# A change to a kernel

A Trainium2 kernel in raw Bass. Each change is traced through the code before it is run; then its result is given, and at the end why.

## The inputs

From the reference program:

~~~python
D_MODEL = 1024
BATCH = 1
SEQ = 512
DEPTH = 1
CHUNK = 64
A_HEADS = D_MODEL // 128
A_HEAD_DIM = 64
A_LEFT_CHUNKS = 8
A_BAND = A_LEFT_CHUNKS + 1
A_MAX_REL = 128
B_HEADS = D_MODEL // 128
B_Q_LORA = D_MODEL // 4
B_KV_LORA = D_MODEL // 8
B_NOPE = 64
B_ROPE = 32
B_V_DIM = 64
B_QK_DIM = B_NOPE + B_ROPE
ROPE_THETA = 10000.0
Q_BLOCK = 128
A_WIDTH = A_HEADS * A_HEAD_DIM
B_WIDTH = B_HEADS * B_V_DIM
D_MIX = A_WIDTH + B_WIDTH
IN_COLS = 3 * A_WIDTH + B_Q_LORA + B_KV_LORA + B_ROPE
D_FF = ((8 * D_MODEL // 3 + 127) // 128) * 128
EPS = 1e-6
NEG_INF = -1e30
CONV_WIDTH = D_MODEL // 2
RWKV_WIDTH = D_MODEL - CONV_WIDTH
RWKV_HEAD = 64
RWKV_HEADS = RWKV_WIDTH // RWKV_HEAD
CONV_K = 31
DECAY_LORA = 64
A_LORA = 64
GATE_LORA = 160
D_FF_2 = 2816
FFN_CONV_K = 3
N_RWKV_IN = 3 * RWKV_WIDTH + DECAY_LORA + A_LORA + GATE_LORA
N_IN = 2 * CONV_WIDTH + N_RWKV_IN
RMS_EPS = 1e-6
LN_EPS = 1e-5
LNX_EPS = 64e-5
_drawn_inputs = setup_inputs
def setup_inputs(seed=0):
    out = dict(first_inputs(seed))
    for name, value in second_inputs(seed + 1).items():
        if name != "x":
            out[name + "_2"] = value
    return out
def setup_inputs(seed=0):
    import zlib
    import numpy as np
    out = dict(_drawn_inputs(seed))
    spreads = {}
    factors = {'mix_norm': 4.59,
     'a_q_norm': 8.0,
     'a_k_norm': 8.0,
     'b_q_lat_norm': 8.0,
     'b_kv_lat_norm': 7.97,
     'b_q_nope_norm': 8.0,
     'b_q_rope_norm': 8.0,
     'b_k_nope_norm': 8.0,
     'b_k_rope_norm': 8.0,
     'ffn2_norm': 2.696,
     'mix_pre_g_2': 2.737,
     'mix_post_g_2': 3.769,
     'conv_dw_b_2': 7.093,
     'conv_ln_g_2': 15.96,
     'conv_ln_b_2': 37.096,
     'w2_2': 5.873,
     'k_k_2': 39.82,
     'k_a_2': 3.992,
     'lnx_g_2': 18.68,
     'lnx_b_2': 50.85,
     'ffn_pre_g_2': 2.869,
     'ffn_post_g_2': 4.144,
     'ffn_dw_b_2': 7.506}
    for name, (base, spread) in spreads.items():
        noise = np.random.default_rng([zlib.crc32(name.encode()), seed]).standard_normal(out[name].shape)
        drawn = base * np.exp(spread * noise) if base else spread * noise
        out[name] = __import__('jax').numpy.asarray(drawn.astype(out[name].dtype))
    for name, factor in factors.items():
        out[name] = (out[name] * factor).astype(out[name].dtype)
    return out
~~~

## The kernel

This version passes the check below. Parts that the changes do not touch are left out, as marked.

~~~python
from contextlib import ExitStack
import numpy as np
import concourse.bass as bass
from concourse import mybir
P = 128
T = 512
NT = T // P
D = 1024
KD = D // P
DFF = 2816
KF = DFF // P
CH = 64
NC = T // CH
RING = 4
SLAB = KD * P
DOWN_CUT = [(0, 8), (8, 16), (16, 22)]
CONV_K = 31
# ... lines 18 to 25 left out
SLABS = [("gu1", 2 * KF), ("down1", 24), ("in1", 16), ("uq", 2), ("ukv", 1), ("out1", 8),
# ... lines 27 to 33 left out
SLAB_AT, N_SLABS = starts(SLABS)
# ... lines 35 to 83 left out
def build(nc, x_in, slabs, ada_in, vec_in, both_in, block1_in, block2_in, rope_in, relb_in, lora_in, g2b_in,
          y_out):
    ctx = ExitStack()
    with ctx:
        base = -(-nc.sbuf_base // 64) * 64
        cursor = [base]
        def place(name, cols, dt=F32, offset=None):
            if offset is None:
                offset = cursor[0]
                cursor[0] += -(-4 * cols // 32) * 32
            return nc.alloc_sbuf_tensor_at(name, [P, cols], dt, offset=offset)
        def tiles(t, n, w=T):
            return t[:, 0:n * w].rearrange("p (n w) -> p n w", n=n)
        xT_t = place("xT", KD * T)
        h_at = cursor[0]
# ... lines 99 to 112 left out
        tmp = tiles(tmp_t, 6)
        act_hi, act_lo = tiles(acth_t, KF), tiles(actl_t, KF)
        def slot(name, at, n, dt=F32, w=T):
            assert at * T + n * w <= 2 * KF * T, name
            return tiles(place(name, n * w, dt, offset=arena + 4 * T * at), n, w)
# ... lines 118 to 120 left out
        cq_hi, cq_lo = slot("cq_hi", 26, 2, F32R), slot("cq_lo", 28, 2, F32R)
        ckv_hi, ckv_lo = slot("ckv_hi", 30, 1, F32R), slot("ckv_lo", 31, 1, F32R)
        rope, vb, relb = slot("rope", 32, 2), slot("vb", 34, 4), slot("relb", 38, 2)
# ... lines 124 to 140 stand in the diff
        def vec(k, j=0, n=1):
            return vec_t[:, VEC_AT[k] + j:VEC_AT[k] + j + n]
        def const(k):
            for t, at, cols in ((both_t, BOTH_AT, BOTH_COLS), (block1_t, BLOCK1_AT, BLOCK1_COLS),
                                (block2_t, BLOCK2_AT, BLOCK2_COLS)):
                if k in at:
                    return t[:, at[k]:at[k] + dict(cols)[k]]
# ... lines 148 to 152 left out
        n_std, n_rs = small_t[:, 0:4], small_t[:, 4:8]
# ... lines 154 to 156 left out
        rk_rs, d_end, omka = small_t[:, 200:216], small_t[:, 216:232], small_t[:, 232:236]
        sems = {}
        def S(name):
            if name not in sems:
                sems[name] = ctx.enter_context(nc.semaphore(name))
            return sems[name]
        def chunk(m, e, g, c):
            return m[CH * e:CH * e + CH, g, CH * c:CH * c + CH]
# ... lines 165 to 168 left out
        block = ctx.enter_context(nc.Block())
# ... lines 170 to 201 left out
        def _(pe):
            mm = nc.tensor.matmul
# ... lines 204 to 207 left out
            def product(out, n, r, act_h, act_l, ks=range(KD), first=0, start=True, stop=True, wait_k=None):
                pe.wait_ge(S("w_split"), n + 1)
                for i, k in enumerate(ks):
# ... lines 211 to 215 left out
                    last = passes(out, hi, lo, act_h[:, first + k, :], act_l[:, first + k, :], a, b)
# ... lines 217 to 222 left out
            def stat(out, square, mask, start, width):
                for t in range(NT):
                    last = mm(out[:, width * t:width * t + width], square[:, P * t:P * t + P], mask,
                              start=start and t == 0, stop=True, skip_group_check=True)
                return last
            def spread(out, cols, heads):
                w = P // heads
                for t in range(NT):
                    for e in range(heads):
                        c = cols[:, heads * t + e:heads * t + e + 1].to_broadcast([P, w])
                        if heads == 1:
                            last = nc.tensor.transpose(out[:, P * t:P * t + P], c, ident)
                        else:
                            last = mm(out[w * e:w * e + w, P * t:P * t + P], c, ident, start=True, stop=True,
                                      skip_group_check=True)
                return last
# ... lines 239 to 390 left out
            def turn(s):
# ... lines 392 to 394 left out
                for kt in range(s % NT + 1):
                    last = nc.tensor.transpose(bank[3 + s % 2][:, P * kt:P * kt + P], prob[:, s % 3, P * kt:P * kt + P], ident)
                last.then_inc(S("turned"), 1)
            def values(h):
# ... lines 399 to 402 left out
                for kt in range(NT):
                    last = mm(bank[5 + (h // 2) % 2][CH * (h % 2):CH * (h % 2) + CH, P * kt:T],
# ... lines 405 to 431 left out
            def project(m):
                if m >= 4:
                    pe.wait_ge(S("in2_raw"), m - 3 if m <= 18 else 16 + (m - 19) // 2)
                product(bank[m % 4], at + m, (at + m) % RING, h_hi, h_lo, wait_k=after_norm("mixpre") if m == 0 else None)\
                    .then_inc(S("slab_done"), 1)
            made = []
            def made_in(pairs, name, g, half, bk=None, cs=range(NC)):
                out = bank[len(made) % 6]
                if len(made) >= 6:
                    before, value = made[-6]
                    pe.wait_ge(S("rk_" + before), value)
                made.append((name, 2 * half + g + 1))
                for i, (lhs, rhs, skip) in enumerate(pairs):
                    for c in range(NC):
                        if c < skip:
                            continue
                        for e in range(2):
                            r = const("eye64")[CH * e:CH * e + CH, :] if rhs is None else chunk(rhs, e, g, c)
                            last = mm(out[CH * e:CH * e + CH, CH * c:CH * c + CH], chunk(lhs, e, g, c), r,
                                      start=i == 0 and c == 0, stop=i == len(pairs) - 1, skip_group_check=True)
# ... lines 452 to 501 stand in the diff
                    made_in([(mP, mQ, 0)], "q1", g, half)
                    made_in([(mQ, mP, 0)], "p1", g, half)
# ... lines 504 to 510 left out
                for g in range(2):
# ... lines 512 to 515 left out
                    made_in([(mP, mQ, 0)], "q3", g, half)
                for g in range(2):
# ... lines 518 to 523 stand in the diff
                        made_in([(mR, None, 0)], f"rt{lvl}", g, half)
                        made_in([(off, mR, 0)], f"y{lvl}", g, half)
                    for g in range(2):
# ... lines 527 to 532 stand in the diff
                    ready("tq", g, half)
                    made_in([(mMT, tokV, 0)], "x", g, half)
                    made_in([(mR, tokQ, 0)], "w", g, half)
                for g in range(2):
# ... lines 537 to 539 left out
                    made_in([(mW, tokB, 0)], "g", g, half)
                for g in range(2):
# ... lines 542 to 552 stand in the diff
                        for e in range(2):
                            last = mm(bank[6 + g][CH * e:CH * e + CH, CH * c:CH * c + CH], chunk(mG, e, g, c),
                                      chunk(src, e, g, 0 if c == 1 else c), start=True, stop=True, skip_group_check=True)
                        last.then_inc(S(f"rk_step{g}"), 1)
# ... lines 557 to 565 stand in the diff
                    v = 2 * half + g + 1
                    pe.wait_ge(S("rk_dsq"), v)
                    stat(bank[7], tmp[:, g, :], const("head2"), True, 2).then_inc(S("rk_dst"), 1)
# ... lines 569 to 575 stand in the diff
                made.append(("y", 2 * half + g + 1))
                for c in range(NC):
                    for e in range(2):
                        o = out[CH * e:CH * e + CH, CH * c:CH * c + CH]
# ... lines 580 to 586 stand in the diff
            def made_plain(name, lhs, rhs, g, half):
                out = bank[len(made) % 6]
                before, value = made[-6]
# ... lines 590 to 618 stand in the diff
            at = SLAB_AT["up"]
            def up_pair(i, u, wait_k=None):
                for m in range(2):
                    n = 2 * u + m
                    pe.wait_ge(S("taps"), i * 4 + (n + 1))
                    product(bank[n], i * 4 + (at + n), (at + n) % RING, h_hi, h_lo,
                            wait_k=wait_k if m == 0 else None).then_inc(S("slab_done"), 1)
# ... lines 626 to 632 left out
        def _(act):
# ... lines 634 to 701 left out
            def softmax(s):
                h, q = divmod(s, NT)
                L = P * (q + 1)
# ... lines 705 to 709 left out
                src = prob[:, s % 3, 0:L] if h < 8 else bank[s % 3][:, 0:L]
# ... lines 711 to 749 left out
            def raw_in(m):
                act.wait_ge(S("slab_done"), SLAB_AT["in2"] + m + 1)
                if m >= 2:
                    act.wait_ge(S("in2_shifted"), m - 1)
                else:
                    act.wait_ge(S("shift_zero"), 1)
                f(shift[:, m % 2, 4:516], bank[m % 4][:, :], ACT.Copy).then_inc(S("in2_raw"), 1)
            moved = [0]
            def move(name, dst, g, half, n_before, scale=1.0):
                n = MADE * half + n_before
                act.wait_ge(S("rk_mm"), n + 1)
                f(dst[:, g, :], bank[n % 6][:, :], ACT.Copy, scale=scale).then_inc(S("rk_" + name), 1)
            def head_std(stat_name, v, done, eps, scale):
# ... lines 763 to 769 stand in the diff
                        act.wait_ge(S("lora_mm"), 3 * G + i + 1)
                        src = bank[4 + (3 * G + i) % 2][:, :]
# ... lines 772 to 795 stand in the diff
                    move("q1", mQ, g, half, 18 + 2 * g)
                    move("p1", mP, g, half, 18 + 2 * g + 1)
                for g in range(2):
                    act.wait_ge(S("rk_mm"), MADE * half + 22 + 3 * g + 3)
                    move("q2", mQ, g, half, 22 + 3 * g + 1)
                    move("p2", mP, g, half, 22 + 3 * g + 2)
# ... lines 802 to 807 stand in the diff
                        act.wait_ge(S("rk_" + ("r3" if lvl == 1 else "r4")), 2 * half + g + 1)
# ... lines 809 to 814 stand in the diff
                n += 4
                for g in range(2):
# ... lines 817 to 820 left out
                for g in range(2):
                    move("d", mQ, g, half, n + 2 + g)
# ... lines 823 to 851 stand in the diff
            norm_squares("mixpost", mid_a, lambda j: act.wait_ge(S("mid_a"), j + 1))
            norm_squares("ffnpre", xT, lambda j: act.wait_ge(S("norm_lo"), 8 * 5 + j + 1))
            norm_hi("ffnpre")
            with act.Fori(0, KF // 2) as i:
                for u in range(2):
                    act.wait_ge(S("up_product"), i * 2 + (u + 1))
                    for m in range(2):
                        n = 2 * u + m
                        act.wait_ge(S("slab_done"), i * 4 + (SLAB_AT["up"] + n + 1))
                        w2 = vec_t[:, bass.ds(i * 12 + (VEC_AT["ffn_dw_w"] + 3 * n + 2), 1)]
                        b = vec_t[:, bass.ds(i * 4 + (VEC_AT["ffn_dw_b"] + n), 1)]
                        f(tmp[:, n, :], bank[n][:, :], ACT.Identity, bias=b, scale=w2).then_inc(S("tap2"), 1)
                    act.wait_ge(S("taps"), i * 4 + (4 + 2 * u + 1))
                    f(tmp[:, 2 * u, :], tmp[:, 2 * u, :], ACT.Silu).then_inc(S("up_silu"), 1)
            norm_squares("ffnpost", mid_h, lambda j: act.wait_ge(S("mid_h"), j + 1))
        @block.vector
        def _(dve):
            v = nc.vector
            step = [0]
            def link(ins):
                step[0] += 1
                ins.then_inc(S("vector_step"), 1)
                dve.wait_ge(S("vector_step"), step[0])
# ... lines 875 to 956 left out
            def apply(dst, gain, scale=None):
                r = applied[0]
                dve.wait_ge(S("hd_spread"), r + 1)
                ins = v.scalar_tensor_tensor(out=dst, in0=dst, scalar=gain, in1=bank[6 if r % 2 == 0 else 4][:, :],
# ... lines 961 to 1086 left out
            v.memset(tmp_t[:, 2 * T + 516:2 * T + 520], 0.0).then_inc(S("shift_zero"), 1)
            link(v.tensor_scalar(omka, vec("k_a", 0, 4), -1.0, 1.0, ALU.mult, ALU.add))
            def shifted(m, dst, rows_=slice(0, P)):
                raw = shift[:, m % 2, :]
                dve.wait_ge(S("in2_raw"), m + 1)
                link(v.tensor_tensor(dst, raw[rows_, 3:515], raw[rows_, 4:516], ALU.subtract))
                v.scalar_tensor_tensor(out=dst, in0=dst, scalar=vec("mu", m)[rows_, :], in1=raw[rows_, 4:516],
                                       op0=ALU.mult, op1=ALU.add).then_inc(S("in2_shifted"), 1)
            def move(name, half, n_before, g, ins):
                n = MADE * half + n_before
                dve.wait_ge(S("rk_mm"), n + 1)
# ... lines 1098 to 1136 stand in the diff
                    move("p0", half, 8 + 5 * g, g, lambda b: masked(mP, b, "np0", g))
                    dve.wait_ge(S("rk_p0"), n0 + g + 1)
                    v.tensor_tensor(rows(mR, g), rows(mP, g), every_chunk(const("eye64")), ALU.add).then_inc(S("rk_r0"), 1)
                    n = MADE * half + 8 + 5 * g + 1
                    dve.wait_ge(S("rk_mm"), n + 1)
                    masked(mO1, bank[n % 6], "off32", g)
                    masked(mO2, bank[n % 6], "off64", g)
                    masked(mQ, bank[n % 6], "nq0", g).then_inc(S("rk_q0"), 1)
# ... lines 1145 to 1167 stand in the diff
                         lambda b: v.tensor_tensor(rows(mG, g), b[:, :].rearrange("p (c t) -> p c t", c=NC),
                                                   every_chunk(const("eye64")), ALU.add))
                n += 4
                for g in range(2):
                    de = d_end[:, 8 * g:8 * g + 8].unsqueeze(2).to_broadcast([P, NC, CH])
# ... lines 1173 to 1180 stand in the diff
                        dve.wait_ge(S("rk_hd"), n0 + g + 1)
# ... lines 1182 to 1188 stand in the diff
                    dve.wait_ge(S("rk_dstd"), G + 1)
                    v.reciprocal(r, r).then_inc(S("rk_drs"), 1)
                    dve.wait_ge(S("rk_dspread"), G + 1)
                    link(v.scalar_tensor_tensor(out=mP[:, g, :], in0=mQ[:, g, :], scalar=vec("lnx_g", G), in1=bank[6][:, :],
# ... lines 1193 to 1237 stand in the diff
                dve.wait_ge(S("slab_done"), SLAB_AT["out2"] + m + 1)
                sum_squares("mixpost", m - 1)
                v.tensor_copy(mid_a[:, m, :], bank[m % 4][:, :]).then_inc(S("mid_a"), 1)
            norm_add("mixpost", mid_a, "ffnpre")
            norm_split("ffnpre", gs["ffnpre"])
            with dve.Fori(0, KF // 2) as i:
                for u in range(2):
                    for m in range(2):
# ... lines 1246 to 1248 left out
                        v.scalar_tensor_tensor(out=tmp[:, n, 1:T], in0=bank[n][:, 0:T - 1], scalar=w[1], in1=tmp[:, n, 1:T],
                                               op0=ALU.mult, op1=ALU.add).then_inc(S("tap1"), 1)
# ... lines 1251 to 1268 left out
def _layout(inp):
# ... lines 1270 to 1294 left out
    for half in range(2):
# ... lines 1296 to 1329 left out
    lora = np.stack([np.concatenate([w["w2_2"], w["a2_2"]], 0), w["g2_2"][:P]], 1)
# ... lines 1331 to 1347 left out
~~~

## The check

Each version is built for the chip and then run in the instruction-level simulator with its race detector on. The run must end, and the outputs must be finite and agree with the reference within bounds. A version can fail by a data race, a semaphore race, a deadlock, NaN or inf, wrong values, a read of memory that it has not written, or a refusal by the build. The simulator fills memory that was never written with NaN and refuses most reads of bytes that still belong to an earlier tile.

## Change 1, to the kernel above

~~~diff
--- before.py
+++ after.py
@@ -124,17 +124,20 @@
         adaw = slot("adaw", 40, 2, w=SLAB)
         probT = slot("probT", 23, 8)
         prob = slot("prob", 31, 3)
-        rk_r, rk_k, rk_v, rk_w, rk_a, rk_g = (slot("rk_" + n, 2 * i, 2) for i, n in enumerate("rkvwag"))
-        tokV, tokK, tokB, tokQ = (slot("tok_" + n, 12 + 2 * i, 2) for i, n in enumerate("vkbq"))
-        mMT, mMR, mAR = (slot("m_" + n, 20 + 2 * i, 2) for i, n in enumerate(("mt", "mr", "ar")))
-        mP, mQ, mR, mO1, mO2 = (slot("m_" + n, 26 + 2 * i, 2) for i, n in enumerate(("p", "q", "r", "o1", "o2")))
-        rk_b, y_keep = slot("rk_b", 36, 2), slot("y_keep", 38, 2)
-        lora, lora_act = slot("lora", 40, 2), slot("lora_act", 42, 2)
-        mW, mX, mZ, mS = rk_k, rk_w, rk_a, rk_v
+        conv_in, conv_out, conv_gate = slot("conv_in", 0, 4, w=T + 32), slot("conv_out", 5, 4), slot("conv_gate", 9, 1)
+        rk_r, rk_k, rk_v = (slot("rk_" + n, 10 + 4 * i, 4) for i, n in enumerate("rkv"))
+        rk_w, rk_a, rk_g = (slot("rk_" + n, 22 + 2 * i, 2) for i, n in enumerate("wag"))
+        mP, mQ, mR, mO1, mO2 = (slot("m_" + n, 28 + 2 * i, 2) for i, n in enumerate(("p", "q", "r", "o1", "o2")))
+        rk_b, lora, lora_act = slot("rk_b", 38, 2), slot("lora", 40, 2), slot("lora_act", 42, 2)
+        tokV, tokK, tokB, tokQ, mMT, mMR, mAR = (
+            tiles(place("h_" + n, 2 * T, offset=h_at + 8 * T * i), 2)
+            for i, n in enumerate(("tok_v", "tok_k", "tok_b", "tok_q", "mt", "mr", "ar")))
+        mX, mZ = rk_w, rk_a
         mG, mHD = mO1, mO2
         g2b, lora_act2 = g2b_t, tmp[:, 5, :]
         shift = tmp_t[:, 2 * T:2 * T + 2 * 516].rearrange("p (n w) -> p n w", n=2)
-        conv_in, conv_out, conv_gate = slot("conv_in", 0, 4, w=T + 32), slot("conv_out", 5, 4), slot("conv_gate", 9, 2)
+        def of_half(m, half):
+            return m[:, 2 * half:2 * half + 2, :]
         mid_a = slot("mid_a", 0, KD)
         mid_h = tiles(place("mid_h", KD * T, offset=h_at), KD)
         bank = [ctx.enter_context(nc.psum_tensor(f"bank{i}", [P, T], F32))[:, :] for i in range(8)]
@@ -452,50 +455,55 @@
                 return last.then_inc(S("rk_mm"), 1)
             def ready(name, g, half):
                 pe.wait_ge(S("rk_" + name), 2 * half + g + 1)
-            def recurrence(half):
-                for g in range(2):
-                    G = 2 * half + g
+            def lora_products(half):
+                for n in range(6 * half, 6 * half + 6):
+                    G, i = divmod(n, 3)
                     fs = slice(P * G, P * G + P)
-                    for i in range(3):
-                        n = 3 * G + i
-                        if n == 0:
-                            pe.wait_ge(S("lora_in"), 48)
-                            pe.wait_ge(S("lora_act"), 3)
-                        if n >= 2:
-                            pe.wait_ge(S("lora_out"), n - 1)
-                        out = bank[4 + n % 2]
-                        if i < 2:
-                            r = slice(CH * i, CH * i + CH)
-                            mm(out[:, :], lora[r, 0, fs], lora_act[r, 0, :], start=True, stop=True).then_inc(S("lora_mm"), 1)
-                        else:
-                            mm(out[:, :], lora[:, 1, fs], lora_act[:, 1, :], start=True, stop=False)
-                            mm(out[:, :], g2b[0:32, fs], lora_act2[0:32, :], start=False, stop=True).then_inc(S("lora_mm"), 1)
+                    if n == 0:
+                        pe.wait_ge(S("lora_in"), 48)
+                        pe.wait_ge(S("lora_act"), 3)
+                    if n >= 2:
+                        pe.wait_ge(S("lora_out"), n - 1)
+                    out = bank[4 + n % 2]
+                    if i < 2:
+                        r = slice(CH * i, CH * i + CH)
+                        mm(out[:, :], lora[r, 0, fs], lora_act[r, 0, :], start=True, stop=True).then_inc(S("lora_mm"), 1)
+                    else:
+                        mm(out[:, :], lora[:, 1, fs], lora_act[:, 1, :], start=True, stop=False)
+                        mm(out[:, :], g2b[0:32, fs], lora_act2[0:32, :], start=False, stop=True).then_inc(S("lora_mm"), 1)
+            def key_norms(half):
                 for g in range(2):
                     v = 2 * half + g + 1
                     pe.wait_ge(S("rk_ksq"), v)
                     if v > 1:
-                        pe.wait_ge(S("rk_rsd"), v - 1)
+                        pe.wait_ge(S("rk_rsd" if g else "rk_dstd"), v - 1)
                     stat(bank[7], tmp[:, g, :], const("head2"), True, 2).then_inc(S("rk_kst"), 1)
-                for g in range(2):
-                    v = 2 * half + g + 1
-                    pe.wait_ge(S("rk_krs"), 2 * half + 2)
-                    spread(bank[6], rk_rs[:, 8 * g:8 * g + 8], 2).then_inc(S("rk_kspread"), 1)
-                    pe.wait_ge(S("rk_bz"), v)
-                    mm(bank[7][:, :], const("block"), mR[:, g, :], start=True, stop=True).then_inc(S("rk_bsum"), 1)
-                    pe.wait_ge(S("rk_bonus"), v)
-                for g in range(2):
-                    pe.wait_ge(S("lora_out"), 6 * half + 6)
+            def key_spread(half, g):
+                v = 2 * half + g + 1
+                pe.wait_ge(S("rk_krs"), 2 * half + 2)
+                if v > 1:
+                    pe.wait_ge(S("rk_bonus"), v - 1)
+                pe.wait_ge(S("rk_rsd"), 2 * half + 2)
+                spread(bank[6], rk_rs[:, 8 * g:8 * g + 8], 2).then_inc(S("rk_kspread"), 1)
+                pe.wait_ge(S("rk_bz"), v)
+                mm(bank[7][:, :], const("block"), mR[:, g, :], start=True, stop=True).then_inc(S("rk_bsum"), 1)
+            def recurrence(half):
+                r_, k_, v_ = (of_half(m, half) for m in (rk_r, rk_k, rk_v))
+                mW, mS = k_, v_
+                for g in range(2):
+                    pe.wait_ge(S("in2_shifted"), 9 + 6 * half)
+                    made_in([(v_, None, 0)], "tv", g, half)
+                for g in range(2):
                     ready("factors", g, half)
-                    made_in([(rk_v, None, 0)], "tv", g, half)
-                    made_in([(rk_k, None, 0)], "tk", g, half)
+                    made_in([(k_, None, 0)], "tk", g, half)
                     made_in([(rk_a, None, 0)], "tb", g, half)
                     made_in([(rk_w, None, 0)], "tq", g, half)
                 for g in range(2):
                     made_in([(rk_a, rk_w, 0)], "p0", g, half)
                     made_in([(rk_w, rk_a, 0)], "q0", g, half)
-                    made_in([(rk_k, rk_w, 0)], "mt", g, half)
-                    made_in([(rk_a, rk_r, 0)], "ar", g, half)
-                    made_in([(rk_k, rk_r, 0)], "mr", g, half)
+                    made_in([(k_, rk_w, 0)], "mt", g, half)
+                    made_in([(rk_a, r_, 0)], "ar", g, half)
+                    made_in([(k_, r_, 0)], "mr", g, half)
                 for g in range(2):
                     ready("p0", g, half)
                     ready("q0", g, half)
@@ -518,6 +526,8 @@
                     ready("r2", g, half)
                     ready("q3", g, half)
                     made_in([(mQ, mR, 0)], "r3", g, half)
+                if half:
+                    conv_mean()
                 for lvl, off in ((1, mO1), (2, mO2)):
                     for g in range(2):
                         ready("r3" if lvl == 1 else "r4", g, half)
@@ -527,6 +537,8 @@
                         ready(f"rt{lvl}", g, half)
                         ready(f"y{lvl}", g, half)
                         made_in([(mP, mQ, 0)], "r4" if lvl == 1 else "r5", g, half)
+                    if half and lvl == 1:
+                        conv_stats()
                 for g in range(2):
                     ready("mt", g, half)
                     ready("r5", g, half)
@@ -542,11 +554,15 @@
                     ready("z", g, half)
                     made_in([(tokK, tokV, 0), (tokB, mZ, 0)], "hd", g, half)
                     made_in([(mW, mAR, 0)], "rho", g, half)
+                if half:
+                    conv_spread()
                 for c in range(1, NC - 1):
                     for g in range(2):
                         if c == 1:
                             ready("hd", g, half)
                             ready("g", g, half)
+                            if half:
+                                pe.wait_ge(S("conv_t"), 4)
                         else:
                             pe.wait_ge(S(f"rk_state{g}"), (NC - 2) * half + c - 1)
                         src = mHD if c == 1 else mS
@@ -557,9 +573,8 @@
                 for g in range(2):
                     pe.wait_ge(S(f"rk_state{g}"), (NC - 2) * (half + 1))
                     ready("rho", g, half)
-                    made_y(g, half)
-                for g in range(2):
-                    v = 2 * half + g + 1
+                    made_y(g, half, r_, mS)
+                for g in range(2):
                     ready("y", g, half)
                     made_plain("d", const("center"), mP, g, half)
                 for g in range(2):
@@ -569,7 +584,7 @@
                     pe.wait_ge(S("rk_drs"), v)
                     spread(bank[6], rk_rs[:, 8 * g:8 * g + 8], 2).then_inc(S("rk_dspread"), 1)
                     pe.wait_ge(S("rk_out"), v)
-            def made_y(g, half):
+            def made_y(g, half, r_, mS):
                 out = bank[len(made) % 6]
                 before, value = made[-6]
                 pe.wait_ge(S("rk_" + before), value)
@@ -580,7 +595,7 @@
                         mm(o, chunk(tokV, e, g, c), chunk(mMR, e, g, c), start=c == 0, stop=False, skip_group_check=True)
                         if c:
                             s = mHD if c == 1 else mS
-                            mm(o, chunk(s, e, g, 0 if c == 1 else c), chunk(rk_r, e, g, c), start=False, stop=False,
+                            mm(o, chunk(s, e, g, 0 if c == 1 else c), chunk(r_, e, g, c), start=False, stop=False,
                                skip_group_check=True)
                         last = mm(o, chunk(mZ, e, g, c), chunk(mAR, e, g, c), start=False, stop=True, skip_group_check=True)
                 last.then_inc(S("rk_mm"), 1)
@@ -590,29 +605,38 @@
                 pe.wait_ge(S("rk_" + before), value)
                 made.append((name, 2 * half + g + 1))
                 mm(out[:, :], lhs, rhs[:, g, :], start=True, stop=True).then_inc(S("rk_mm"), 1)
-            for m in range(9):
+            def conv_mean():
+                for j in range(4):
+                    pe.wait_ge(S("conv"), 4 * (CONV_K - 1) + j + 1)
+                    last = mm(bank[6][:, :], const("mean512"), conv_out[:, j, :], start=j == 0, stop=j == 3)
+                last.then_inc(S("conv_mean"), 1)
+            def conv_stats():
+                for j in range(4):
+                    pe.wait_ge(S("conv_square"), j + 1)
+                    stat(bank[7], tmp[:, j % 2, :], const("ones"), j == 0, 1).then_inc(S("conv_stat"), 1)
+            def conv_spread():
+                pe.wait_ge(S("conv_rs"), 1)
+                pe.wait_ge(S("conv_d"), 4)
+                spread(bank[6], n_rs, 1).then_inc(S("conv_spread"), 1)
+            for m in range(23):
                 project(m)
-            pe.wait_ge(S("in2_raw"), 9)
-            recurrence(0)
-            pe.wait_ge(S("rk_d"), 2)
-            for m in range(9, 15):
-                project(m)
-            pe.wait_ge(S("in2_raw"), 15)
-            recurrence(1)
-            pe.wait_ge(S("rk_d"), 4)
-            for m in range(15, 23):
-                project(m)
-            for j in range(4):
-                pe.wait_ge(S("conv"), 4 * (CONV_K - 1) + j + 1)
-                if j == 0:
+                if m == 9:
+                    lora_products(0)
+                if m == 11:
+                    key_norms(0)
+                if m in (13, 14):
+                    key_spread(0, m - 13)
+            for half in range(2):
+                if half:
+                    lora_products(1)
+                    key_norms(1)
+                    key_spread(1, 0)
+                    key_spread(1, 1)
+                else:
                     pe.wait_ge(S("in2_raw"), 19)
-                last = mm(bank[0][:, :], const("mean512"), conv_out[:, j, :], start=j == 0, stop=j == 3)
-            last.then_inc(S("conv_mean"), 1)
-            for j in range(4):
-                pe.wait_ge(S("conv_square"), j + 1)
-                stat(bank[7], tmp[:, j % 2, :], const("ones"), j == 0, 1).then_inc(S("conv_stat"), 1)
-            pe.wait_ge(S("conv_rs"), 1)
-            spread(bank[6], n_rs, 1).then_inc(S("conv_spread"), 1)
+                pe.wait_ge(S("rk_bonus"), 2 * half + 2)
+                recurrence(half)
+            pe.wait_ge(S("rk_out"), 4)
             short("out2", "mid_a", 0, lambda k: pe.wait_ge(S("mix_split"), k + 1), "mixpost")
             norm_stats("ffnpre")
             norm_spread("ffnpre")
@@ -763,7 +787,7 @@
                 act.wait_ge(S(stat_name), v)
                 g = (v - 1) % 2
                 f(rk_rs[:, 8 * g:8 * g + 8], bank[7][:, 0:8], ACT.Sqrt, bias=eps, scale=scale).then_inc(S(done), 1)
-            def recurrence(half):
+            def lora_outs(half):
                 for g in range(2):
                     G = 2 * half + g
                     for i, (dst, bias) in enumerate(((rk_w, "w0"), (rk_a, "a0"), (rk_g, None))):
@@ -772,24 +796,30 @@
                         if bias:
                             f(dst[:, g, :], src, ACT.Sigmoid, bias=vec(bias, G)).then_inc(S("lora_out"), 1)
                         else:
+                            if half:
+                                act.wait_ge(S("rk_out"), 2)
                             f(dst[:, g, :], src, ACT.Copy).then_inc(S("lora_out"), 1)
-                for g in range(2):
-                    v = 2 * half + g + 1
-                    act.wait_ge(S("rk_kk"), v)
+            def key_squares(half):
+                for g in range(2):
+                    act.wait_ge(S("rk_kk"), 2 * half + g + 1)
                     f(tmp[:, g, :], mP[:, g, :], ACT.Square).then_inc(S("rk_ksq"), 1)
+            def key_stds(half):
                 for g in range(2):
                     head_std("rk_kst", 2 * half + g + 1, "rk_rsd", 0.0, 1.0)
-                for g in range(2):
-                    v = 2 * half + g + 1
-                    act.wait_ge(S("rk_cum"), v)
+            def decays(half):
+                for g in range(2):
+                    act.wait_ge(S("rk_cum"), 2 * half + g + 1)
                     f(mMR[:, g, :], mO1[:, g, :], ACT.Exp, scale=-DECAY).then_inc(S("rk_exp"), 1)
                     f(mAR[:, g, :], mO1[:, g, :], ACT.Exp, scale=DECAY).then_inc(S("rk_exp"), 1)
                     f(tokQ[:, g, :], mO2[:, g, :], ACT.Exp, scale=-DECAY).then_inc(S("rk_exp"), 1)
-                for g in range(2):
-                    move("tv", tokV, g, half, 4 * g)
-                    move("tk", tokK, g, half, 4 * g + 1)
-                    move("tb", tokB, g, half, 4 * g + 2, scale=-1.0)
-                    move("tq", tokQ, g, half, 4 * g + 3)
+            def recurrence(half):
+                mW = of_half(rk_k, half)
+                for g in range(2):
+                    move("tv", tokV, g, half, g)
+                for g in range(2):
+                    move("tk", tokK, g, half, 2 + 3 * g)
+                    move("tb", tokB, g, half, 3 + 3 * g, scale=-1.0)
+                    move("tq", tokQ, g, half, 4 + 3 * g)
                 for g in range(2):
                     act.wait_ge(S("rk_mm"), MADE * half + 18 + 2 * g + 2)
                     act.wait_ge(S("rk_r0"), 2 * half + g + 1)
@@ -802,6 +832,12 @@
                 for g in range(2):
                     act.wait_ge(S("rk_mm"), MADE * half + 28 + 2 * g + 2)
                     move("q3", mQ, g, half, 28 + 2 * g + 1)
+                if half:
+                    for j in range(4):
+                        act.wait_ge(S("conv_d"), j + 1)
+                        if j >= 2:
+                            act.wait_ge(S("conv_stat"), j - 1)
+                        f(tmp[:, j % 2, :], conv_out[:, j, :], ACT.Square).then_inc(S("conv_square"), 1)
                 n = 34
                 for lvl in (1, 2):
                     for g in range(2):
@@ -809,6 +845,9 @@
                         move(f"rt{lvl}", mP, g, half, n + 2 * g)
                         move(f"y{lvl}", mQ, g, half, n + 2 * g + 1)
                     n += 6
+                if half:
+                    act.wait_ge(S("conv_stat"), 4)
+                    f(n_std, bank[7][:, 0:4], ACT.Sqrt, bias=1e-5, scale=1.0 / 512).then_inc(S("conv_std"), 1)
                 for g in range(2):
                     move("x", mX, g, half, n + 2 * g)
                     move("w", mW, g, half, n + 2 * g + 1)
@@ -823,29 +862,30 @@
                     act.wait_ge(S("rk_d"), 2 * half + g + 1)
                     f(tmp[:, g, :], mQ[:, g, :], ACT.Square).then_inc(S("rk_dsq"), 1)
                     head_std("rk_dst", 2 * half + g + 1, "rk_dstd", 64e-5, 1.0 / 64)
-            for m in range(9):
+            for m in range(15):
                 raw_in(m)
                 if m == 3:
                     act.wait_ge(S("in2_shifted"), 3)
                     f(lora_act[0:CH, 0, :], lora_act[0:CH, 0, :], ACT.Tanh).then_inc(S("lora_act"), 1)
                     f(lora_act[:, 1, :], lora_act[:, 1, :], ACT.Sigmoid).then_inc(S("lora_act"), 1)
                     f(lora_act2[0:32, :], lora_act2[0:32, :], ACT.Sigmoid).then_inc(S("lora_act"), 1)
-            recurrence(0)
-            for m in range(9, 15):
-                raw_in(m)
-            recurrence(1)
+                if m == 9:
+                    lora_outs(0)
+                if m == 11:
+                    key_squares(0)
+                    key_stds(0)
             for j in range(4):
                 act.wait_ge(S("slab_done"), SLAB_AT["in2"] + 15 + 2 * j + 2)
-                if j >= 2:
-                    act.wait_ge(S("in2_raw"), 15 + j - 1)
-                f(conv_gate[:, j % 2, :], bank[(15 + 2 * j + 1) % 4][:, :], ACT.Sigmoid).then_inc(S("conv_gate"), 1)
-            for j in range(4):
-                act.wait_ge(S("conv_d"), j + 1)
-                if j >= 2:
-                    act.wait_ge(S("conv_stat"), j - 1)
-                f(tmp[:, j % 2, :], conv_out[:, j, :], ACT.Square).then_inc(S("conv_square"), 1)
-            act.wait_ge(S("conv_stat"), 4)
-            f(n_std, bank[7][:, 0:4], ACT.Sqrt, bias=1e-5, scale=1.0 / 512).then_inc(S("conv_std"), 1)
+                if j >= 1:
+                    act.wait_ge(S("in2_raw"), 15 + j)
+                f(conv_gate[:, 0, :], bank[(15 + 2 * j + 1) % 4][:, :], ACT.Sigmoid).then_inc(S("conv_gate"), 1)
+            for half in range(2):
+                if half:
+                    lora_outs(1)
+                    key_squares(1)
+                    key_stds(1)
+                decays(half)
+                recurrence(half)
             for j in range(4):
                 act.wait_ge(S("conv_t"), j + 1)
                 f(conv_out[:, j, :], conv_out[:, j, :], ACT.Silu, bias=vec("conv_ln_b", j)).then_inc(S("conv_silu"), 1)
@@ -1098,39 +1138,53 @@
                 ins(bank[n % 6]).then_inc(S("rk_" + name), 1)
             def masked(dst, src, mask, g):
                 return v.tensor_tensor(rows(dst, g), src[:, :].rearrange("p (c t) -> p c t", c=NC), every_chunk(const(mask)), ALU.mult)
-            def recurrence(half):
-                m0 = 3 + 6 * half
-                for i, dst in enumerate((rk_r, rk_k, rk_v)):
-                    for g in range(2):
-                        shifted(m0 + 2 * i + g, dst[:, g, :])
-                n0 = 2 * half
-                for g in range(2):
-                    G = n0 + g
-                    dve.wait_ge(S("in2_shifted"), m0 + 6)
-                    v.tensor_scalar(mP[:, g, :], rk_k[:, g, :], vec("k_k", G), None, ALU.mult).then_inc(S("rk_kk"), 1)
-                    dve.wait_ge(S("lora_out"), 3 * G + 3)
-                    link(v.tensor_scalar(mQ[:, g, :], rk_a[:, g, :], vec("k_a", G), omka[:, G:G + 1], ALU.mult, ALU.add))
-                    link(v.tensor_tensor(rk_k[:, g, :], rk_k[:, g, :], mQ[:, g, :], ALU.mult))
-                    v.scalar_tensor_tensor(out=mR[:, g, :], in0=rk_r[:, g, :], scalar=vec("r_k", G), in1=rk_k[:, g, :],
-                                           op0=ALU.mult, op1=ALU.mult).then_inc(S("rk_bz"), 1)
-                    link(v.tensor_tensor_scan(mO1[:, g, :], const("keep"), rk_w[:, g, :], 0.0, ALU.mult, ALU.add))
-                    v.tensor_tensor(mO2[:, g, :], mO1[:, g, :], rk_w[:, g, :], ALU.subtract).then_inc(S("rk_cum"), 1)
+            def shifted_half(half, i):
+                shifted(3 + 6 * half + i, (rk_r, rk_k, rk_v)[i // 2][:, 2 * half + i % 2, :])
+            def prepare(half, g):
+                G = 2 * half + g
+                r_, k_ = rk_r[:, G, :], rk_k[:, G, :]
+                dve.wait_ge(S("in2_shifted"), 9 + 6 * half)
+                v.tensor_scalar(mP[:, g, :], k_, vec("k_k", G), None, ALU.mult).then_inc(S("rk_kk"), 1)
+                dve.wait_ge(S("lora_out"), 3 * G + 3)
+                link(v.tensor_scalar(mQ[:, g, :], rk_a[:, g, :], vec("k_a", G), omka[:, G:G + 1], ALU.mult, ALU.add))
+                link(v.tensor_tensor(k_, k_, mQ[:, g, :], ALU.mult))
+                v.scalar_tensor_tensor(out=mR[:, g, :], in0=r_, scalar=vec("r_k", G), in1=k_,
+                                       op0=ALU.mult, op1=ALU.mult).then_inc(S("rk_bz"), 1)
+                link(v.tensor_tensor_scan(mO1[:, g, :], const("keep"), rk_w[:, g, :], 0.0, ALU.mult, ALU.add))
+                v.tensor_tensor(mO2[:, g, :], mO1[:, g, :], rk_w[:, g, :], ALU.subtract).then_inc(S("rk_cum"), 1)
+            def key_rs(half):
                 for g in range(2):
                     r = rk_rs[:, 8 * g:8 * g + 8]
-                    dve.wait_ge(S("rk_rsd"), n0 + g + 1)
+                    dve.wait_ge(S("rk_rsd"), 2 * half + g + 1)
                     link(v.tensor_scalar(r, r, 1e-12, None, ALU.max))
                     v.reciprocal(r, r).then_inc(S("rk_krs"), 1)
-                for g in range(2):
-                    dve.wait_ge(S("rk_kspread"), n0 + g + 1)
-                    link(v.tensor_tensor(mP[:, g, :], mP[:, g, :], bank[6][:, :], ALU.mult))
-                    dve.wait_ge(S("rk_bsum"), n0 + g + 1)
-                    v.tensor_tensor(rk_b[:, g, :], rk_v[:, g, :], bank[7][:, :], ALU.mult).then_inc(S("rk_bonus"), 1)
+            def key_scale(half, g):
+                G = 2 * half + g
+                dve.wait_ge(S("rk_kspread"), G + 1)
+                link(v.tensor_tensor(mP[:, g, :], mP[:, g, :], bank[6][:, :], ALU.mult))
+                dve.wait_ge(S("rk_bsum"), G + 1)
+                v.tensor_tensor(rk_b[:, g, :], rk_v[:, G, :], bank[7][:, :], ALU.mult).then_inc(S("rk_bonus"), 1)
+            taps = [(k, j) for k in range(CONV_K) for j in range(4)]
+            def convolve(n):
+                for k, j in taps[:n]:
+                    w, src = vec("conv_w", CONV_K * j + k), conv_in[:, j, 2 + k:2 + k + T]
+                    if k == 0:
+                        dve.wait_ge(S("in2_raw"), 15 + j + 1)
+                        v.tensor_scalar(conv_out[:, j, :], src, w, vec("conv_b", j), ALU.mult, ALU.add).then_inc(S("conv"), 1)
+                        continue
+                    dve.wait_ge(S("conv"), 4 * (k - 1) + j + 1)
+                    v.scalar_tensor_tensor(out=conv_out[:, j, :], in0=src, scalar=w, in1=conv_out[:, j, :],
+                                           op0=ALU.mult, op1=ALU.add).then_inc(S("conv"), 1)
+                del taps[:n]
+            def recurrence(half):
+                n0 = 2 * half
+                r_, k_, mS = (of_half(m, half) for m in (rk_r, rk_k, rk_v))
                 for g in range(2):
                     dve.wait_ge(S("rk_exp"), 3 * (n0 + g) + 3)
                     link(v.tensor_tensor(rk_a[:, g, :], rk_a[:, g, :], mP[:, g, :], ALU.mult))
                     v.tensor_tensor(rk_a[:, g, :], rk_a[:, g, :], mAR[:, g, :], ALU.mult)
-                    v.tensor_tensor(rk_k[:, g, :], rk_k[:, g, :], mAR[:, g, :], ALU.mult)
-                    v.tensor_tensor(rk_r[:, g, :], rk_r[:, g, :], mMR[:, g, :], ALU.mult)
+                    v.tensor_tensor(k_[:, g, :], k_[:, g, :], mAR[:, g, :], ALU.mult)
+                    v.tensor_tensor(r_[:, g, :], r_[:, g, :], mMR[:, g, :], ALU.mult)
                     v.tensor_copy(d_end[:, 8 * g:8 * g + 8], rows(mMR, g)[:, :, CH - 1])
                     v.tensor_tensor(rk_w[:, g, :], mP[:, g, :], tokQ[:, g, :], ALU.mult).then_inc(S("rk_factors"), 1)
                 for g in range(2):
@@ -1145,23 +1199,36 @@
                     move("mt", half, 8 + 5 * g + 2, g, lambda b: masked(mMT, b, "su", g))
                     move("ar", half, 8 + 5 * g + 3, g, lambda b: masked(mAR, b, "niu", g))
                     move("mr", half, 8 + 5 * g + 4, g, lambda b: masked(mMR, b, "iu", g))
+                    convolve(5)
                 def add_r(name, n_before, g, op=ALU.add):
                     move(name, half, n_before, g, lambda b: v.tensor_tensor(mR[:, g, :], mR[:, g, :], b[:, :], op))
                 for g in range(2):
                     dve.wait_ge(S("rk_r0"), n0 + g + 1)
                     add_r("r1", 22 + 3 * g, g)
+                    convolve(7)
                 for g in range(2):
                     dve.wait_ge(S("rk_r1"), n0 + g + 1)
                     add_r("r2", 28 + 2 * g, g)
+                    convolve(6)
                 for g in range(2):
                     dve.wait_ge(S("rk_r2"), n0 + g + 1)
                     add_r("r3", 32 + g, g)
+                    convolve(5)
+                if half:
+                    convolve(len(taps))
+                    dve.wait_ge(S("conv_mean"), 1)
+                    for j in range(4):
+                        v.tensor_tensor(conv_out[:, j, :], conv_out[:, j, :], bank[6][:, :], ALU.subtract).then_inc(S("conv_d"), 1)
                 n = 34
                 for lvl in (1, 2):
                     for g in range(2):
                         dve.wait_ge(S("rk_r3" if lvl == 1 else "rk_r4"), n0 + g + 1)
                         add_r("r4" if lvl == 1 else "r5", n + 4 + g, g, ALU.subtract)
+                        convolve(6 if lvl == 1 else 4)
                     n += 6
+                if half:
+                    dve.wait_ge(S("conv_std"), 1)
+                    v.reciprocal(n_rs, n_std).then_inc(S("conv_rs"), 1)
                 n += 4
                 for g in range(2):
                     move("g", half, n + 2 * g + 1, g,
@@ -1173,8 +1240,13 @@
                     move("hd", half, n + 2 * g, g,
                          lambda b: v.tensor_tensor(rows(mHD, g), b[:, :].rearrange("p (c t) -> p c t", c=NC), de, ALU.mult))
                     move("rho", half, n + 2 * g + 1, g,
-                         lambda b: v.tensor_tensor(rk_r[:, g, :], rk_r[:, g, :], b[:, :], ALU.add))
+                         lambda b: v.tensor_tensor(r_[:, g, :], r_[:, g, :], b[:, :], ALU.add))
                 n += 4
+                if half:
+                    dve.wait_ge(S("conv_spread"), 1)
+                    for j in range(4):
+                        v.scalar_tensor_tensor(out=conv_out[:, j, :], in0=conv_out[:, j, :], scalar=vec("conv_ln_g", j),
+                                               in1=bank[6][:, :], op0=ALU.mult, op1=ALU.mult).then_inc(S("conv_t"), 1)
                 for c in range(1, NC - 1):
                     for g in range(2):
                         dve.wait_ge(S(f"rk_step{g}"), (NC - 2) * half + c)
@@ -1182,7 +1254,6 @@
                         v.scalar_tensor_tensor(out=mS[:, g, CH * (c + 1):CH * (c + 2)], in0=bank[6 + g][:, CH * c:CH * c + CH],
                                                scalar=d_end[:, 8 * g + c:8 * g + c + 1], in1=mHD[:, g, CH * c:CH * c + CH],
                                                op0=ALU.mult, op1=ALU.add).then_inc(S(f"rk_state{g}"), 1)
-                out = y_keep if half == 0 else rk_b
                 for g in range(2):
                     G = n0 + g
                     r = rk_rs[:, 8 * g:8 * g + 8]
@@ -1193,45 +1264,38 @@
                                                 op0=ALU.mult, op1=ALU.mult))
                     link(v.scalar_tensor_tensor(out=mP[:, g, :], in0=mP[:, g, :], scalar=vec("lnx_b", G), in1=rk_b[:, g, :],
                                                 op0=ALU.add, op1=ALU.add))
-                    v.tensor_tensor(out[:, g, :], mP[:, g, :], rk_g[:, g, :], ALU.mult).then_inc(S("rk_out"), 1)
+                    v.tensor_tensor(r_[:, g, :], mP[:, g, :], rk_g[:, g, :], ALU.mult).then_inc(S("rk_out"), 1)
             shifted(0, lora_act[:, 0, :])
             shifted(1, lora_act[:, 1, :])
             shifted(2, lora_act2[0:32, :], slice(0, 32))
-            recurrence(0)
-            recurrence(1)
-            dve.wait_ge(S("rk_out"), 4)
             for j in range(4):
-                link(v.memset(conv_in[:, j, 0:32], 0.0))
+                v.memset(conv_in[:, j, 0:32], 0.0).then_inc(S("conv_zero"), 1)
+            for m in range(3, 15):
+                shifted_half((m - 3) // 6, (m - 3) % 6)
+                if m in (9, 10):
+                    prepare(0, m - 9)
+                if m == 11:
+                    key_rs(0)
+                if m in (13, 14):
+                    key_scale(0, m - 13)
             for j in range(4):
                 dve.wait_ge(S("conv_gate"), j + 1)
-                v.tensor_tensor(conv_in[:, j, 32:], conv_gate[:, j % 2, :], bank[(15 + 2 * j) % 4][:, :], ALU.mult)\
+                v.tensor_tensor(conv_in[:, j, 32:], conv_gate[:, 0, :], bank[(15 + 2 * j) % 4][:, :], ALU.mult)\
                     .then_inc(S("in2_raw"), 1)
-            for k in range(CONV_K):
-                for j in range(4):
-                    w, src = vec("conv_w", CONV_K * j + k), conv_in[:, j, 2 + k:2 + k + T]
-                    if k == 0:
-                        dve.wait_ge(S("in2_raw"), 15 + j + 1)
-                        v.tensor_scalar(conv_out[:, j, :], src, w, vec("conv_b", j), ALU.mult, ALU.add).then_inc(S("conv"), 1)
-                        continue
-                    dve.wait_ge(S("conv"), 4 * (k - 1) + j + 1)
-                    v.scalar_tensor_tensor(out=conv_out[:, j, :], in0=src, scalar=w, in1=conv_out[:, j, :],
-                                           op0=ALU.mult, op1=ALU.add).then_inc(S("conv"), 1)
-            dve.wait_ge(S("conv_mean"), 1)
-            for j in range(4):
-                dve.wait_ge(S("conv"), 4 * (CONV_K - 1) + j + 1)
-                v.tensor_tensor(conv_out[:, j, :], conv_out[:, j, :], bank[0][:, :], ALU.subtract).then_inc(S("conv_d"), 1)
-            dve.wait_ge(S("conv_std"), 1)
-            v.reciprocal(n_rs, n_std).then_inc(S("conv_rs"), 1)
-            dve.wait_ge(S("conv_spread"), 1)
-            for j in range(4):
-                dve.wait_ge(S("conv_d"), j + 1)
-                v.scalar_tensor_tensor(out=conv_out[:, j, :], in0=conv_out[:, j, :], scalar=vec("conv_ln_g", j),
-                                       in1=bank[6][:, :], op0=ALU.mult, op1=ALU.mult).then_inc(S("conv_t"), 1)
-            dve.wait_ge(S("slab_done"), SLAB_AT["out2"])
+            dve.wait_ge(S("conv_zero"), 4)
+            for half in range(2):
+                if half:
+                    for g in range(2):
+                        prepare(1, g)
+                    key_rs(1)
+                    for g in range(2):
+                        key_scale(1, g)
+                recurrence(half)
+            dve.wait_ge(S("rk_out"), 4)
             for j in range(8):
                 if j < 4:
                     dve.wait_ge(S("conv_silu"), j + 1)
-                src = conv_out[:, j, :] if j < 4 else (y_keep if j < 6 else rk_b)[:, j % 2, :]
+                src = conv_out[:, j, :] if j < 4 else rk_r[:, j - 4, :]
                 link(v.tensor_copy(h_hi[:, j, :], src))
                 v.tensor_tensor(h_lo[:, j, :], src, h_hi[:, j, :], ALU.subtract).then_inc(S("mix_split"), 1)
             for m in range(KD):
~~~

### Trace

1. Hunks in order.
- Layout: `conv_in` 0 (4×544 cols), `conv_out` 5–9, `conv_gate` 9, `rk_r/k/v` 10–22 (four tiles each), `rk_w/a/g` 22–28, `mP..mO2` 28–38, `rk_b` 38, `lora` 40, `lora_act` 42. Seven `tok*`/`m*` tiles move to `h_at`.
- PE: `recurrence` is split into `lora_products` (banks 4, 5), `key_norms` (7), `key_spread` (6, 7) and the rest. `conv_mean` (6), `conv_stats` (7) and `conv_spread` (6) go inside half 1. All 23 projections run first.
- ACT: the same split; one gate buffer; convolution squares and root go inside half 1.
- DVE: `prepare`, `key_rs`, `key_scale`; the taps are cut into `convolve(n)` pieces; the result goes to `rk_r`.

2. Layout. The arena has 44 slots. `conv_in` takes 2176 columns = 4.25 slots, below 5; `lora_act` ends at 44. Seven tiles of 8T bytes at `h_at` end at 56T; `h_hi` and `h_lo`, if adjacent, take 64T (their placement is left out). Do the new tiles overwrite `h_hi` while projections read it? The first writes are `decays(0)` on ACT, after the gate loop's j=3 wait `SLAB_AT["in2"] + 15 + 6 + 2`, which is all 23 products. Closed by that wait.

3. Projection phase, possible cycles. After `project(9)` PE runs `lora_products(0)`, needing `lora_act` 3 (ACT, m=3) and `lora_out` n−1 (ACT `lora_outs(0)`, after `raw_in(9)`). DVE `prepare(0,0)` after `shifted(9)` needs `lora_out` 3, available. At m=11 ACT squares need `rk_kk` 2, given by `prepare(0,1)` at m=10. PE `key_norms(0)` needs `rk_ksq`, and for g=1 `rk_rsd` 1 from `key_stds`. `key_spread(0,1)` after `project(14)` needs `rk_bonus` 1, from `key_scale(0,0)` after `shifted(13)`, whose raw data came from `project(13)`. No cycle.

4. Gates. `conv_gate[:, 0, :]` is rewritten for j≥1 after `in2_raw` 15+j, that is, after DVE used gate j−1. Projection 19 waits 16, 21 waits 17; banks 3, 0, 1, 2 are then read out. PE waits `in2_raw` 19 before the first `made_in` in bank 0. Banks 4 and 5 are free because `rk_bonus` 2 follows `lora_out` 6. These orders hold.

5. Made indices. PE order is tv0, tv1, then tk, tb, tq for each g: 0, 1, 2–4, 5–7. ACT uses `g`, `2 + 3 * g`, `3 + 3 * g`, `4 + 3 * g`: the same. Later positions start at 8 as before. Per half the count runs 34 + 12 + 4 + 4 + 4 + 2 + 2 = 62, in half 0 giving y in banks 4, 5 and d in banks 0, 1; both are waited for before `lora_products(1)` reuses bank 4.

6. Taps. Half 0 issues 10 + 14 + 12 + 10 + 12 + 8 = 66. Half 1 issues 46 to reach 112, then `convolve(len(taps))` does the last 12, total 124. Each tap with k ≥ 1 waits `4 * (k - 1) + j + 1`, its own predecessor for that j. The wait `conv_zero` 4 precedes the first tap, so its zero margin is written. The count agrees with `conv_mean`'s last wait 4·30+4 = 124.

7. Start of half 1. ACT `lora_outs(1)` overwrites `rk_w`, `rk_a` after `lora_mm` 7 and up, which PE issues after half 0's last reads; `rk_g` waits `rk_out` 2. `key_norms(1)` for g=0 waits `rk_dstd` 2 before writing bank 7. `key_spread(1,0)` waits `rk_bonus` 2, and bank 6's earlier reader is behind `rk_out` 2. Progress continues to the triangular solve.

8. `conv_mean`. PE issues r3 for both g, then waits `conv` 124. DVE takes r3 for both g, finishes the taps, then waits `conv_mean` 1. PE sums into bank 6 and DVE gives `conv_d` 4. No cycle here.

9. Convolution squares in half 1. ACT, after the two q3 moves, runs:
`act.wait_ge(S("conv_d"), j + 1)`, `if j >= 2: act.wait_ge(S("conv_stat"), j - 1)`, then the square into `tmp[:, j % 2, :]`.
j=0 and j=1 pass. At j=2 ACT waits `conv_stat` ≥ 1. Who increments it, and can that be reached? Only `conv_stats()` does, and it is called under `if half and lvl == 1:` after level 1's second g loop.

10. PE on the way to `conv_stats()`. After `conv_mean`, level 1 waits `ready("r3")`, satisfied, and issues rt1 and y1 for both g. Then the second loop has `ready(f"rt{lvl}", g, half)`: `rk_rt1` ≥ 2·1+0+1 = 3. Half 0 gave 2. The third comes from ACT's `move(f"rt{lvl}", mP, g, half, n + 2 * g)`, which stands in ACT's level loop, after the four squares.

11. Is there another way out? ACT runs its stream in order: ScalarE's queue is strict FIFO by the Trainium skill's PSUM page, and the wait sits on that stream anyway. `rk_rt1` has no other printed incrementer. `conv_stat` starts at 0, as half 0 skips both convolution blocks. So ACT stands at j=2 for `conv_stat` 1; PE stands before `conv_stats()` for `rk_rt1` 3, which only ACT gives. DVE meanwhile waits for the r4 product of level 1, which PE cannot issue. The cycle does not depend on timing.

12. Remaining places. `conv_std` and `conv_spread` follow in orders that would fit if reached: ACT takes the root after both levels' moves, DVE the reciprocal after r5. `conv_spread` and the first step are separated by `conv_t` 4. The final split reads `rk_r[:, j - 4, :]` after `rk_out` 4. None of these is reached.

13. Weighing. Half 0 and the projection phase show no race or unwritten read in the printed lines. The first certain failure is the ACT/PE cycle in half 1: two `tmp` slots hold only two squares, while PE consumes none until after moves that ACT has placed behind squares 2 and 3. The forecast is a deadlock.

Verdict before the run: it deadlocks (chance of passing: 3 in 100).

### Result

The version deadlocked.

~~~text
DeadlockException: Deadlock detected!
simulate(): machine quiescent with 7 timeline(s) still parked — deadlock:
  Core 0: ACT waits for PE, PE waits for ACT.
  The program has branches, so an instruction said to be still to come may never run.
  Core 0: ACT is stuck at I-8933 (Activation, kernel.py:840): conv_stat (Sem199) is 0 and must be >= 1. PE I-6215 (Matmult, kernel.py:228) would add 1, but comes 37 instructions after I-6175, where PE is stuck; 3 more instructions would add to it.
  Core 0: PE is stuck at I-6175 (EventSemaphore, just before kernel.py:453): rk_rt1 (Sem172) is 2 and must be >= 3. ACT I-8939 (Activation, kernel.py:785) would add 1, but comes 4 instructions after I-8933, where ACT is stuck; 1 more instruction would add to it.
  Core 0: PL is stuck at I-237 (EventSemaphore, just before kernel.py:196): slab_done (Sem111) is 186 and must be >= 187. PE I-6800 (Matmult, kernel.py:210) would add 1, but comes 563 instructions after I-6175, where PE is stuck; 39 more instructions would add to it.
  Core 0: DVE is stuck at I-11048 (TensorTensor, kernel.py:1204): rk_mm (Sem152) is 100 and must be >= 101. PE I-6191 (Matmult, kernel.py:453) would add 1, but comes 16 instructions after I-6175, where PE is stuck; 23 more instructions would add to it.
  Core 0: SP is stuck at I-11483 (FusedRegOps, just before kernel.py:184): w_split (Sem107) is 190 and must be >= 191. PL I-222 (TensorTensor, kernel.py:198) adds 1 on each pass of its loop, and PL is stuck in that loop at I-237; 3 more instructions would add to it.
~~~

## Trying a fix

Steps 9 to 11 found it: ACT at kernel.py:840 needs `conv_stat` 1 (value 0) for square j=2, while PE before line 453 needs `rk_rt1` 3 (value 2), ACT's later move. A repair must free the `tmp` slots first; `conv_stats()` directly behind `conv_mean()` does.

~~~diff
--- before.py
+++ after.py
@@ -529,4 +529,5 @@
                 if half:
                     conv_mean()
+                    conv_stats()
                 for lvl, off in ((1, mO1), (2, mO2)):
                     for g in range(2):
@@ -538,6 +539,4 @@
                         ready(f"y{lvl}", g, half)
                         made_in([(mP, mQ, 0)], "r4" if lvl == 1 else "r5", g, half)
-                    if half and lvl == 1:
-                        conv_stats()
                 for g in range(2):
                     ready("mt", g, half)
~~~

PE now alternates with ACT over the two `tmp` slots: squares 0 and 1 need only `conv_d`, and each statistic frees a slot before the next square. DVE gives `conv_d` without needing level 1. Bank 7 stays untouched until the first step, behind `conv_t` 4, so the root reads it intact. Made indices do not change. The remaining risk is a race or a value fault later in half 1 or in the output phase, which the deadlock hid. Chance of passing: 85 in 100.

The patched version passed the check.

The pass confirms that the cycle is gone and that nothing hidden behind it fails the check; the patched version was not run on a chip. The patch cures the fault and keeps the taps spread over both halves and the convolution's mean, statistics and scaling inside half 1. It gives up the place behind level 1: PE's rt1 and y1 products now stand behind all four statistics. Placing squares 2 and 3 behind ACT's level 1 moves would keep it, untested. So the sentence before the patch that a repair must free the `tmp` slots first is too strict: a repair may also let ACT issue the level 1 moves before it waits for a slot.

## Why change 1 failed

Each engine's stream is in order, and two waits deadlock when each needs an increment that stands behind the other; the printed code decides this. Before the change the same two slots and wait were safe, because PE ran its statistics right after `conv_mean`, needing no other ACT work in between. A chip would hang too: the Trainium skill's architecture page says engines synchronise only through semaphores, and its hang page lists unsatisfiable waits. This was not run on a chip.

The trace in hindsight. The forecast of a deadlock was right, and steps 9 to 11 decided it. Recounted: 62 products per half, 66 taps in half 0 and 46 before the last 12, 23 projections, all agree; 62 also fits `rk_mm` at 100, which is 62 + 34 + 4. Step 1's "All 23 projections run first" holds against the two calls of `recurrence`, but as step 3 says, half 0's `lora_products`, `key_norms` and `key_spread` run between projections. Step 2 left the placement of `h_hi` and `h_lo` conditional, since those lines are left out. The deadlock shows that the run got as far as level 1 of half 1. The later places in step 12 were not reached by that run; the patched version passed with them unchanged.

To carry over. When a producer and a consumer share a buffer of N slots and either one's work is moved, check for each k whether the consumer's use k now waits, directly or through other engines, for something that the producer issues only behind its wait for fill k + N. Here N is 2 and k is 1.
